# A change to a kernel

A Trainium2 kernel in raw Bass. Each change is traced through the code before it is run; then its result is given, and at the end why.

## The inputs

From the reference program:

~~~python
D_MODEL = 1024
BATCH = 1
SEQ = 256
DEPTH = 2
CHUNK = 64
Q_BLOCK = 128
HEAD_DIM = 64
EPS = 1e-6
ROPE_THETA = 500000.0
ROPE_DIMS = HEAD_DIM // 4
A_HEADS = 4
A_VDIM = 2 * HEAD_DIM
B_HEADS = 8
B_LEFT_CHUNKS = 8
B_BAND = (B_LEFT_CHUNKS + 1) * CHUNK
REL_CLIP = 128
C_HEADS = 8
BRANCH_WIDTH = 512
N_BRANCH = 3
PEER_HEADS = 8
N_KEYS = 128
N_EXPERTS = N_KEYS * N_KEYS
PEER_QDIM = 256
PEER_HALF = PEER_QDIM // 2
PEER_TOPK = 16
PEER_TOKEN_BLOCK = 128
A_QK_W = A_HEADS * 2 * HEAD_DIM
A_V_W = A_HEADS * A_VDIM
B_W = B_HEADS * HEAD_DIM
C_W = C_HEADS * HEAD_DIM
GATE_W = N_BRANCH * D_MODEL
SPLIT_SIZES = (A_QK_W, A_QK_W, A_V_W, B_W, B_W, B_W, C_W, C_W, C_W, GATE_W)
SPLIT_POINTS = tuple(int(v) for v in np.cumsum(SPLIT_SIZES)[:-1])
IN_COLS = sum(SPLIT_SIZES)
kernel_name = 'hybrid_diff_band_stickbreak_peer'
_drawn_inputs = setup_inputs
def setup_inputs(seed: int = 0) -> dict:
    key = jax.random.key(seed)
    ks = jax.random.split(key, 20)
    nrm = lambda k, shape, sc: jax.random.normal(k, shape, jnp.float32) * sc
    gain = lambda k, shape: 1.0 + 0.02 * jax.random.normal(k, shape, jnp.float32)
    return {
        'x': nrm(ks[0], (BATCH, SEQ, D_MODEL), 1.0),
        'norm1_g': gain(ks[1], (DEPTH, D_MODEL)),
        'w_in': nrm(ks[2], (DEPTH, D_MODEL, IN_COLS), D_MODEL ** -0.5),
        'a_qnorm_g': gain(ks[3], (DEPTH, HEAD_DIM)),
        'a_knorm_g': gain(ks[4], (DEPTH, HEAD_DIM)),
        'lam_q1': nrm(ks[5], (DEPTH, HEAD_DIM), 0.1),
        'lam_k1': nrm(ks[6], (DEPTH, HEAD_DIM), 0.1),
        'lam_q2': nrm(ks[7], (DEPTH, HEAD_DIM), 0.1),
        'lam_k2': nrm(ks[8], (DEPTH, HEAD_DIM), 0.1),
        'a_subln_g': gain(ks[9], (DEPTH, A_VDIM)),
        'b_qnorm_g': gain(ks[10], (DEPTH, HEAD_DIM)),
        'b_knorm_g': gain(ks[11], (DEPTH, HEAD_DIM)),
        'b_rel_bias': nrm(ks[12], (DEPTH, B_HEADS, 2 * REL_CLIP + 1), 0.1),
        'w_branch': nrm(ks[13], (DEPTH, N_BRANCH, BRANCH_WIDTH, D_MODEL), BRANCH_WIDTH ** -0.5),
        'w_out': nrm(ks[14], (DEPTH, D_MODEL, D_MODEL), D_MODEL ** -0.5),
        'norm2_g': gain(ks[15], (DEPTH, D_MODEL)),
        'peer_wq': nrm(ks[16], (DEPTH, D_MODEL, PEER_HEADS * PEER_QDIM), D_MODEL ** -0.5),
        'peer_subkeys': nrm(ks[17], (DEPTH, 2, PEER_HEADS, N_KEYS, PEER_HALF), PEER_HALF ** -0.5),
        'peer_u': nrm(ks[18], (DEPTH, N_EXPERTS, D_MODEL), D_MODEL ** -0.5),
        'peer_v': nrm(ks[19], (DEPTH, N_EXPERTS, D_MODEL), PEER_HEADS ** -0.5),
    }
def setup_inputs(seed=0):
    import zlib
    import numpy as np
    out = dict(_drawn_inputs(seed))
    spreads = {}
    factors = {'b_qnorm_g': 4.161, 'b_knorm_g': 4.197}
    for name, (base, spread) in spreads.items():
        noise = np.random.default_rng([zlib.crc32(name.encode()), seed]).standard_normal(out[name].shape)
        drawn = base * np.exp(spread * noise) if base else spread * noise
        out[name] = __import__('jax').numpy.asarray(drawn.astype(out[name].dtype))
    for name, factor in factors.items():
        out[name] = (out[name] * factor).astype(out[name].dtype)
    return out
~~~

## The kernel

This version passes the check below. Parts that the changes do not touch are left out, as marked.

~~~python
import math
from contextlib import ExitStack
import numpy as np
import concourse.bass as bass
from concourse import mybir
D, T, LAYERS = 1024, 256, 2
P = 128
TT = T // P
KC = D // P
HD = 64
A_HEADS, B_HEADS, C_HEADS = 4, 8, 8
PEER_HEADS, KEYS, TOPK = 8, 128, 16
REL = 128
SLOTS, SLOT = 4, 1024
N_QKV, N_GATE, N_BR, N_OUT, N_WQ = 36, 24, 12, 8, 16
N_STREAM = N_QKV + N_GATE + N_BR + N_OUT + N_WQ
PAIRS = KEYS // 2
EARLY = 20
LATE = PAIRS - EARLY
N_EARLY = 2 * EARLY
N_LAYER = N_STREAM + 4 * PAIRS
N_DVE = N_LAYER - N_EARLY
N_V = N_STREAM + 4 * LATE
ROUNDS = N_LAYER // SLOTS
N_USED = 27 + 12 + 6 + 8
UP_ORDER = (2, 1, 0)
EPS = 1e-6
SCALE = HD ** -0.5
NEG = -1e30
C_N1, C_N2, C_SUB, C_LAMI, C_OML, C_COS, C_SIN = 0, 8, 16, 17, 18, 19, 35
C_GAIN, C_LAM = 51, 307
N_PAR = 563
TOK, VV, QKT, GATE, YT, MRG, BIAS, SCR = 0, 6144, 9216, 15360, 21504, 24576, 26624, 28672
ROPE, LAMW, PAR, MASKS = MRG, MRG + 256, SCR + 3072, SCR + 3072 + 608
SRING, PTR, YSQ, YAN, UPT = 0, 1536, 2560, 3584, 4608
PQT, SSB, CAND, EQ, TOPV, TOPI, TOPF, BV, BP, PAB, PABF, BEST_D = (
# ... lines 37 to 39 left out
    def __init__(self, sem, per_layer, start=0):
        self.sem, self.per_layer, self.start = sem, per_layer, start
    def at(self, layer, n):
        return layer * self.per_layer + (self.start + n)
class Count:
    def __init__(self):
        self.n = 0
    def one(self, ins):
        self.n += 1
def build(nc, x_in, stream, w_u, w_v, subk, params, bias_in, out):
    F = mybir.dt.float32
    FR = mybir.dt.float32r
    U32 = mybir.dt.uint32
    ALU = mybir.AluOpType
    ACT = mybir.ActivationFunctionType
    AX = mybir.AxisListType
    ctx = ExitStack()
    with ctx:
        def sb(name, shape, dt=F):
            return ctx.enter_context(nc.sbuf_tensor(name, shape, dt))
        def sem(name):
            return ctx.enter_context(nc.semaphore(name))
        def overlay(*tensors):
            with ExitStack() as region:
                return [region.enter_context(nc.sbuf_tensor(n, shape, dt)) for n, shape, dt in tensors]
# ... lines 65 to 91 left out
        ps = ctx.enter_context(nc.psum_tensor("ps", [P, 8, 512], F))
        def view(off, *shape):
            n = int(np.prod(shape))
            v = arena[:, off:off + n]
            names = "abcd"[:len(shape)]
            if len(shape) == 1:
                return v
            spec = f"p ({' '.join(names)}) -> p {' '.join(names)}"
            return v.rearrange(spec, **dict(zip(names, shape)))
# ... lines 101 to 103 left out
        gates = view(GATE, 24, T)
# ... lines 105 to 133 left out
        G = view(0, KEYS, T)
# ... lines 135 to 163 left out
        proj_mm = Signal(sem("proj_mm"), 48)
        proj_ev = Signal(sem("proj_ev"), 48)
# ... lines 166 to 177 left out
        score_mm = Signal(sem("score_mm"), 16)
# ... lines 179 to 187 left out
        ya_normed = Signal(sem("ya_normed"), 2)
# ... lines 189 to 214 left out
        wgt_ready = Signal(sem("wgt_ready"), PAIRS, 2)
        v_mm = Signal(sem("v_mm"), PAIRS, 2)
        dve_chain, act_chain, pool_chain = sem("dve_chain"), sem("act_chain"), sem("pool_chain")
        dve_loop = sem("dve_loop")
        seen_sp, seen_dve, seen_pool, seen_pe = sem("seen_sp"), sem("seen_dve"), sem("seen_pool"), sem("seen_pe")
        stored = sem("stored")
        M_CT, M_G0, M_CZ, M_G4, M_G8, M_ABT = 18, 22, 26, 32, 36, 40
        def proj_bank(m):
            return m % 8 if m < 18 else (m - 18) % 4
        def gate_m(g):
            return (M_G0, M_G4, M_G8)[g // 4] + g % 4
        def used(n):
            if n < N_QKV:
                cb, k = n // 4, n % 4
                return (proj_mm, 2 * cb + 2) if k == 3 else (w_used, 3 * cb + k + 1)
# ... lines 230 to 234 left out
                return up_mm, n + 1
            n -= N_BR
            if n < N_OUT:
                return (wout_mm, 2 * (n // 4) + 2) if n % 4 == 3 else (w_used, 39 + 3 * (n // 4) + n % 4 + 1)
            n -= N_OUT
            return (pq_mm, n // 2 + 1) if n % 2 else (w_used, 45 + n // 2 + 1)
        SCORE_BANK = (2, 6)
        def by_head(i):
            return (i % 8) // 4, i % 4
        def c_heads(c):
            if c < 2:
                return 1, c, [c + 2 * j for j in range(4)]
            par_, g = (c - 2) % 2, (c - 2) // 2
            return 0, par_, [par_ + 4 * g, par_ + 4 * g + 2]
# ... lines 249 to 252 left out
            def load(layer, n, slot, source, early=False):
                if early:
                    sp.wait_ge(early_ready.sem, early_ready.at(layer, n))
                else:
                    sp.wait_ge(w_ready.sem, w_ready.at(layer, n))
                sp.sem_inc(seen_sp, 1)
                sp.dma_start(raw[:, slot, :], source).then_inc(w_loaded[slot].sem, 16)
# ... lines 260 to 265 left out
                def load_u(j, n, slot, early=False):
                    load(layer, n, slot, w_u[bass.ds(layer * KEYS + j, 1), :, :].rearrange("a p n -> p (a n)"), early)
                def load_v(j, n, slot):
                    load(layer, n, slot, w_v[bass.ds(layer, 1), :, bass.ds(j, 1), :].rearrange(
                        "a p b n -> p (a b n)"))
# ... lines 271 to 293 left out
        def _(pool):
            own = Count()
            def fill(t, value):
                own.one(nc.gpsimd.memset(t, value).then_inc(pool_chain, 1))
# ... lines 298 to 312 left out
            with pool.Fori(0, LAYERS) as layer:
# ... lines 314 to 322 left out
                def inverse_root(dst, src, count, wait_for, n, ready):
                    pool.wait_ge(wait_for.sem, wait_for.at(layer, n))
                    pool.sem_inc(seen_pool, 1)
                    own.one(nc.gpsimd.tensor_scalar(dst, src, 1.0 / count, EPS, ALU.mult, ALU.add).then_inc(pool_chain, 1))
                    pool.wait_ge(pool_chain, own.n)
                    nc.gpsimd.tensor_tensor(dst, dst, half_neg[:, 0:dst.shape[-1]], ALU.pow
                                            ).then_inc(ready.sem, 1)
# ... lines 330 to 333 left out
                nc.gpsimd.tensor_tensor(bias[:], bias[:],
                                        blockmask[:].unsqueeze(1).broadcast_to([P, B_HEADS, 2 * P]),
                                        ALU.add).then_inc(bias_ready.sem, 1)
                for i in range(8):
                    inverse_root(qk_rs[:, i, :], qk_ss[:, i, :], HD, ss_ready, i + 1, qkrs_ready)
# ... lines 339 to 359 left out
        def _(pe):
# ... lines 361 to 363 left out
            def product(out_, left, right, start, stop, group=False):
                mm(out_, left[0], right[0], start=start, stop=False, skip_group_check=group)
                mm(out_, left[0], right[1], start=False, stop=False, skip_group_check=group)
                return mm(out_, left[1], right[0], start=False, stop=stop, skip_group_check=group)
            pe.wait_ge(constants, 1)
            def transposes(dst, src, count):
                for q in range(count):
                    last = nc.tensor.transpose(dst[:, q * P:(q + 1) * P], src[:, q * P:(q + 1) * P], ident[:])
                return last
            with pe.Fori(0, LAYERS) as layer:
                def norm_transposes(which):
                    for n in range(4):
                        t, half = n // 2, n % 2
                        if half == 0:
                            pe.wait_ge(xs_ready.sem, xs_ready.at(layer, 2 * which + t + 1))
                        transposes(ps[:, n, :], xs[:, t, half * 512:(half + 1) * 512], 4
                                   ).then_inc(normT_mm.sem, 1)
                def by_token(lhs, bank, n0, signal, first_wait, lhs_wait=lambda k: None):
                    for k in range(4):
                        pe.wait_ge(w_ready.sem, w_ready.at(layer, n0 + k + 1))
                        lhs_wait(k)
                        for t in range(TT):
# ... lines 386 to 390 left out
                                               [w[:, (n0 + k) % SLOTS, kc * 512:(kc + 1) * 512] for w in (w_hi, w_lo)],
                                               start=(k == 0 and kc == 0), stop=(k == 3 and kc == 1))
                            if k == 3:
                                last.then_inc(signal.sem, 1)
                        if k < 3:
                            last.then_inc(w_used.sem, 1)
                def by_feature(bank, n0, signal):
                    for c2 in range(2):
                        pe.wait_ge(w_ready.sem, w_ready.at(layer, n0 + c2 + 1))
                        for kc in range(KC):
                            last = product(ps[:, bank, c2 * T:(c2 + 1) * T],
                                           [w[:, (n0 + c2) % SLOTS, kc * P:(kc + 1) * P] for w in (w_hi, w_lo)],
                                           [h[:, kc, :] for h in (hT_hi, hT_lo)], start=(kc == 0), stop=(kc == KC - 1))
                        last.then_inc((w_used if c2 == 0 else signal).sem, 1)
                norm_transposes(0)
                pe.wait_ge(hT_ready.sem, hT_ready.at(layer, 4))
                for cb in range(9):
                    def bank_free(t):
                        if 2 * cb + t >= 8:
                            pe.wait_ge(proj_ev.sem, proj_ev.at(layer, 2 * cb + t - 7))
                    by_token((hT_hi, hT_lo), lambda t: proj_bank(2 * cb + t), 4 * cb, proj_mm, bank_free)
                def feature_tile(m, ten, t):
                    transposes(ps[:, proj_bank(m), :], tok[:, ten, t, :], 4).then_inc(proj_mm.sem, 1)
                for r in range(4):
                    pe.wait_ge(proj_ev.sem, proj_ev.at(layer, 18))
                    feature_tile(M_CT + r, 4 + r // 2, r % 2)
                def gate_tiles(g0):
                    for g in range(g0, g0 + 4):
                        pe.wait_ge(proj_ev.sem, proj_ev.at(layer, gate_m(g) - 3))
                        by_feature(proj_bank(gate_m(g)), N_QKV + 2 * g, proj_mm)
                gate_tiles(0)
                for c in range(6):
                    kt, par_, heads = c_heads(c)
                    pe.wait_ge(proj_ev.sem, proj_ev.at(layer, M_CZ + c - 3))
                    n = (2 - kt) * P
                    for j, h in enumerate(heads):
                        rows = slice(64 * par_, 64 * par_ + 64)
                        last = mm(ps[:, proj_bank(M_CZ + c), j * n:(j + 1) * n],
                                  qkT[rows, 5, h // 2, kt * P:(kt + 1) * P], qkT[rows, 4, h // 2, kt * P:T],
                                  start=True, stop=True)
                    last.then_inc(proj_mm.sem, 1)
                gate_tiles(4)
                pe.wait_ge(masks_ready.sem, masks_ready.at(layer, 1))
# ... lines 434 to 439 left out
                    if kt == 0:
                        g = (c - 2) // 2
                        last = mm(ps[:, 4 + c % 2, :].rearrange("p (h q) -> p h q", h=2)[:, :, P:T], ones,
                                  ce[:, par_, 2 * g * P:(2 * g + 2) * P].rearrange("p (h q) -> p h q", h=2),
                                  start=False, stop=True)
                    last.then_inc(later_mm.sem, 1)
                gate_tiles(8)
                for r in range(8):
                    pe.wait_ge(proj_ev.sem, proj_ev.at(layer, M_ABT + r - 3))
                    pe.wait_ge(qk_normed.sem, qk_normed.at(layer, r + 1))
                    feature_tile(M_ABT + r, r // 2, r % 2)
                pe.wait_ge(a_ready.sem, a_ready.at(layer, 6))
                for o in range(2):
# ... lines 453 to 460 left out
                    last.then_inc(cout_mm.sem, 1)
                def score(i):
                    t, ch = by_head(i)
                    q_, k_ = (0, 1) if i < 8 else (2, 3)
                    for c in range(2):
                        rows = slice(64 * c, 64 * c + 64)
                        last = mm(ps[:, SCORE_BANK[i % 2] + c, 0:(t + 1) * P],
                                  qkT[rows, q_, ch, t * P:(t + 1) * P], qkT[rows, k_, ch, 0:(t + 1) * P],
                                  start=True, stop=True)
                    last.then_inc(score_mm.sem, 1)
                def prob_transposes(i):
                    t, _ = by_head(i)
                    pe.wait_ge(prob_ready.sem, prob_ready.at(layer, i + 1))
                    if i >= 2:
                        pe.wait_ge(probT_ready.sem, probT_ready.at(layer, i - 1))
                    elif i == 0:
                        pe.wait_ge(yc_ready.sem, yc_ready.at(layer, 2))
                    for c in range(1 if i < 8 else 2):
                        last = transposes(ps[:, 4 + i % 2, c * (t + 1) * P:(c + 1) * (t + 1) * P],
                                          sring[:, i % 3, c, :], t + 1)
                    last.then_inc(probT_mm.sem, 1)
                def mix(i):
                    t, ch = by_head(i)
                    pe.wait_ge(probT_ready.sem, probT_ready.at(layer, i + 1))
                    if i >= 8 and ch == 0:
                        pe.wait_ge(ya_normed.sem, ya_normed.at(layer, t + 1))
                    if i < 8:
                        for kt in range(t + 1):
                            last = mm(ps[:, t, ch * P:(ch + 1) * P], ptr[:, i % 2, kt * P:(kt + 1) * P],
                                      vals[:, 0, kt, ch * P:(ch + 1) * P], start=(kt == 0), stop=(kt == t))
                    else:
                        for c in range(2):
                            h = 2 * ch + c
                            for kt in range(t + 1):
                                at = (c * (t + 1) + kt) * P
                                last = mm(ps[64 * c:64 * c + 64, t, ch * P:(ch + 1) * P],
                                          vals[:, 1, kt, h * HD:(h + 1) * HD], ptr[:, i % 2, at:at + P],
                                          start=(kt == 0), stop=(kt == t))
                    last.then_inc(mix_mm.sem, 1)
                pe.wait_ge(proj_ev.sem, proj_ev.at(layer, 48))
                score(0)
                score(1)
                for i in range(16):
                    prob_transposes(i)
                    if i + 2 < 16:
                        score(i + 2)
                    if i:
                        mix(i - 1)
                mix(15)
                pe.wait_ge(probT_ready.sem, probT_ready.at(layer, 16))
                for t in range(TT):
                    pe.wait_ge(ya_normed.sem, ya_normed.at(layer, t + 1))
                    transposes(ps[:, 4 + t, :], yan[:, t, :], 4).then_inc(yaT_mm.sem, 1)
                pe.wait_ge(yb_ready.sem, yb_ready.at(layer, 2))
                for u in range(12):
# ... lines 516 to 578 left out
                def hidden(p, k, slot, n):
                    pe.wait_ge(gelu_ready.sem, gelu_ready.at(layer, p - 1))
                    for e in range(2):
                        pe.wait_ge(w_ready.sem, w_ready.at(layer, n + (e + 1)))
                        for kc in range(KC):
                            last = product(ps[:, k, e * T:(e + 1) * T],
                                           [w[:, slot + e, kc * P:(kc + 1) * P] for w in (w_hi, w_lo)],
                                           [h[:, kc, :] for h in (hT_hi, hT_lo)], start=(kc == 0), stop=(kc == KC - 1))
                    last.then_inc(h_mm.sem, 1)
                def expert_out(p, k, slot, n, final=False):
                    pe.wait_ge(wgt_ready.sem, wgt_ready.at(layer, p + 1))
                    for e in range(2):
                        pe.wait_ge(w_ready.sem, w_ready.at(layer, n + (e + 1)))
                        for t in range(TT):
                            for half in range(2):
                                last = product(ps[:, 4 + 2 * t + half, :],
                                               [w[:, k, e * T + t * P:e * T + (t + 1) * P] for w in (wgt_hi, wgt_lo)],
                                               [w[:, slot + e, half * 512:(half + 1) * 512] for w in (w_hi, w_lo)],
                                               start=False, stop=(final and e == 1), group=True)
                    last.then_inc(v_mm.sem, 1)
                def u_and_v(p, k):
                    hidden(p + 1, 1 - k, 2, p * 4 + (N_STREAM + 2))
                    expert_out(p, k, 0, p * 4 + (N_STREAM + 4))
# ... lines 602 to 614 left out
        def _(act):
# ... lines 616 to 621 left out
            with act.Fori(0, LAYERS) as layer:
# ... lines 623 to 625 left out
                act.dma_start(bias[:].rearrange("p a b -> p (a b)"),
                              bias_in[bass.ds(layer, 1), :, :].rearrange("a p n -> p (a n)")).then_inc(bias_loaded.sem, 16)
                def split(n):
                    if n < SLOTS:
                        act.wait_ge(v_mm.sem, v_mm.at(layer, n // 2 - 1))
                    else:
                        sig, count = used(n - SLOTS)
                        act.wait_ge(sig.sem, sig.at(layer, count))
                    w = w_loaded[n % SLOTS]
                    act.wait_ge(w.sem, w.at(layer, 16 * (n // SLOTS + 1)))
                    f(w_hi[:, n % SLOTS, :], raw[:, n % SLOTS, :], ACT.Copy).then_inc(hi_ready.sem, 1)
                def square_sums():
                    for t in range(TT):
                        f(nsq[:, t, :], x[:, t, :], ACT.Square, accum_out=ssq[:, t:t + 1]
                          ).then_inc(squared.sem, 1)
# ... lines 641 to 648 left out
                for m in range(18):
                    cb, t = m // 2, m % 2
                    if t == 0:
                        for k in range(4):
                            split(4 * cb + k + SLOTS)
                    act.wait_ge(proj_mm.sem, proj_mm.at(layer, m + 1))
                    if cb in normed:
                        f(sq[:, 2 * normed[cb] + t, :], ps[:, proj_bank(m), :], ACT.Square
                          ).then_inc(sq_ready.sem, 1)
                    f(where[cb][:, t, :], ps[:, proj_bank(m), :], ACT.Copy).then_inc(proj_ev.sem, 1)
                def take_feature_tile(m, ten, t):
                    act.wait_ge(proj_mm.sem, proj_mm.at(layer, m + 1))
                    f(qkT[:, ten, :, t * P:(t + 1) * P], ps[:, proj_bank(m), :].rearrange("p (a b) -> p a b", a=4),
                      ACT.Copy).then_inc(proj_ev.sem, 1)
                def take_gates(g0):
                    for g in range(g0, g0 + 4):
                        for k in range(2):
                            split(N_QKV + 2 * g + k + SLOTS)
                        act.wait_ge(proj_mm.sem, proj_mm.at(layer, gate_m(g) + 1))
                        f(gates[:, 2 * g:2 * g + 2, :], ps[:, proj_bank(gate_m(g)), :].rearrange(
                            "p (a b) -> p a b", a=2), ACT.Copy).then_inc(proj_ev.sem, 1)
                for r in range(4):
                    take_feature_tile(M_CT + r, 4 + r // 2, r % 2)
                take_gates(0)
                for c in range(6):
                    act.wait_ge(proj_mm.sem, proj_mm.at(layer, M_CZ + c + 1))
                    own.one(f(ce[:, c, :], ps[:, proj_bank(M_CZ + c), :], ACT.Abs, scale=SCALE).then_inc(act_chain, 1))
                    f(cz[:, c, :], ps[:, proj_bank(M_CZ + c), :], ACT.Copy, scale=SCALE
                      ).then_inc(proj_ev.sem, 1)
                act.wait_ge(act_chain, own.n)
                for i in range(2):
# ... lines 680 to 682 left out
                    f(ce[:, 3 * i:3 * i + 3, :], ce[:, 3 * i:3 * i + 3, :], ACT.Ln, bias=1.0
                      ).then_inc(logs_ready.sem, 1)
                take_gates(4)
                for c in range(6):
                    act.wait_ge(loga_ready.sem, loga_ready.at(layer, c + 1))
                    f(cz[:, c, :], cz[:, c, :], ACT.Exp).then_inc(a_exp.sem, 1)
                take_gates(8)
                act.wait_ge(ss_ready.sem, ss_ready.at(layer, 8))
                for r in range(8):
                    take_feature_tile(M_ABT + r, r // 2, r % 2)
                for o in range(2):
                    act.wait_ge(cout_mm.sem, cout_mm.at(layer, o + 1))
                    f(yT[:, 2, 2 * o:2 * o + 2, :], ps[:, 4 + o, :].rearrange("p (a b) -> p a b", a=2),
                      ACT.Copy).then_inc(yc_ready.sem, 1)
                def take_probT(i):
                    t, _ = by_head(i)
                    n = (1 if i < 8 else 2) * (t + 1) * P
                    act.wait_ge(probT_mm.sem, probT_mm.at(layer, i + 1))
                    if i >= 2:
                        act.wait_ge(mix_mm.sem, mix_mm.at(layer, i - 1))
                    f(ptr[:, i % 2, 0:n], ps[:, 4 + i % 2, 0:n], ACT.Copy).then_inc(probT_ready.sem, 1)
                def take_yb(t):
                    act.wait_ge(mix_mm.sem, mix_mm.at(layer, 12 + 4 * t))
                    f(yT[:, 1, :, t * P:(t + 1) * P], ps[:, t, :].rearrange("p (a b) -> p a b", a=4), ACT.Copy
                      ).then_inc(yb_ready.sem, 1)
                for i in range(16):
                    t, _ = by_head(i)
                    act.wait_ge(smax_ready.sem, smax_ready.at(layer, i + 1))
                    for c in range(2):
                        s = sring[:, i % 3, c, 0:(t + 1) * P]
                        last = f(s, s, ACT.Exp, bias=nmax[:, i, c:c + 1], accum_out=rsum[:, i, c:c + 1])
                    last.then_inc(exp_ready.sem, 1)
                    if i:
                        take_probT(i - 1)
                    if i in (5, 9):
                        t = (i - 5) // 4
                        act.wait_ge(mix_mm.sem, mix_mm.at(layer, 4 * (t + 1)))
                        f(ysq[:, t, :], ps[:, t, :], ACT.Square).then_inc(ya_sq.sem, 1)
                    if i == 14:
                        take_yb(0)
                act.dma_start(subT[:].rearrange("p a b -> p (a b)"),
# ... lines 724 to 726 left out
                take_yb(1)
                act.wait_ge(proj_ev.sem, proj_ev.at(layer, 48))
                for b in UP_ORDER:
                    f(gates[:, 8 * b:8 * b + 8, :], gates[:, 8 * b:8 * b + 8, :], ACT.Sigmoid
# ... lines 731 to 735 left out
                def split_e(slot, rnd, sig, count):
                    act.wait_ge(sig.sem, sig.at(layer, count))
                    act.wait_ge(w_loaded[slot].sem, w_loaded[slot].at(layer, rnd * 16 + 16))
                    f(w_hi[:, slot, :], raw[:, slot, :], ACT.Copy).then_inc(hi_ready.sem, 1)
                for n in range(N_WQ // 2):
                    if n < 6:
# ... lines 742 to 747 left out
                    f(pqT[:, 2 * n:2 * n + 2, :], ps[:, 4 + n % 4, :].rearrange("p (a b) -> p a b", a=2),
                      ACT.Copy).then_inc(pq_ready.sem, 1)
                for n in range(8):
                    act.wait_ge(s_mm.sem, s_mm.at(layer, n + 1))
                    f(scores[:, n // 4, (n % 4) * 4:(n % 4) * 4 + 4, :],
                      ps[:, n, :].rearrange("p (a b) -> p a b", a=4), ACT.Copy).then_inc(s_ready.sem, 1)
                def early_pair(q, k, rnd, first=False):
                    for e in range(2):
                        sig, count = used(N_STREAM - 2 + e) if first else (early_mm, q)
                        split_e(2 * (1 - k) + e, rnd, sig, count)
                    act.wait_ge(early_mm.sem, early_mm.at(layer, q + 1))
                    f(G[:, bass.ds(q * 2 + 2 * LATE, 2), :] if not first else G[:, 2 * LATE:2 * LATE + 2, :],
                      ps[:, 2 + k, :].rearrange("p (a b) -> p a b", a=2), ACT.Gelu).then_inc(early_gelu.sem, 1)
                def early_pairs(q0, count):
                    with act.Fori(0, count // 2) as r:
                        for k in range(2):
                            early_pair(r * 2 + (q0 + k), 1 - k, r + (N_STREAM // SLOTS + (q0 + k + 1) // 2))
                def exponents(t):
                    act.wait_ge(best_ready.sem, best_ready.at(layer, t + 1))
                    f(bd[:, t, :], bd[:, t, :], ACT.Exp).then_inc(best_exp.sem, 1)
# ... lines 768 to 777 left out
                for t in range(TT):
                    act.wait_ge(rtT_mm.sem, rtT_mm.at(layer, t + 1))
                    f(route[:, :, t * P:(t + 1) * P], ps[:, t, 0:3 * P].rearrange("p (a b) -> p a b", a=3),
                      ACT.Copy).then_inc(route_ready.sem, 1)
                with act.Fori(0, T // 16) as it:
                    for b in range(4):
# ... lines 784 to 790 left out
                FIRST = (N_STREAM + N_EARLY) // SLOTS
                def experts(p, k, first=False):
                    rnd = p + FIRST
                    for e in range(2):
                        sig, count = (early_mm, EARLY) if first else (h_mm, p + 1)
                        split_e(2 + e, rnd, sig, count)
                    act.wait_ge(h_mm.sem, h_mm.at(layer, p + 1))
                    act.wait_ge(wgt_ready.sem, wgt_ready.at(layer, p - 1))
                    f(act_h[:, k, :], ps[:, k, :], ACT.Gelu).then_inc(gelu_ready.sem, 1)
                    for e in range(2):
                        sig, count = (h_mm, 1) if first else (v_mm, p)
                        split_e(e, rnd + 1, sig, count)
# ... lines 803 to 819 left out
        def _(dve):
# ... lines 821 to 826 left out
            with dve.Fori(0, LAYERS) as layer:
                def split(n):
                    for i in n:
                        dve.wait_ge(hi_ready.sem, hi_ready.at(layer, i + 1))
                        v.tensor_tensor(w_lo[:, i % SLOTS, :], raw[:, i % SLOTS, :],
                                        w_hi[:, i % SLOTS, :].bitcast(F), ALU.subtract).then_inc(w_ready.sem, 1)
# ... lines 833 to 862 left out
                dve.wait_ge(dve_chain, own.n)
                v.tensor_reduce(lam[:, 0:2], lam_w[:], AX.X, ALU.add).then_inc(lam_sum.sem, 1)
                dve.wait_ge(lam_exp.sem, lam_exp.at(layer, 1))
                own.one(v.tensor_tensor(lam[:, 4:5], lam[:, 2:3], lam[:, 3:4], ALU.subtract).then_inc(dve_chain, 1))
                dve.wait_ge(dve_chain, own.n)
                own.one(v.tensor_scalar(lam[:, 5:6], lam[:, 4:5], par[:, C_LAMI:C_LAMI + 1], -1.0,
                                        ALU.add, ALU.mult).then_inc(dve_chain, 1))
                def head_sums(i):
                    dve.wait_ge(sq_ready.sem, sq_ready.at(layer, i + 1))
                    v.tensor_reduce(qk_ss[:, i, :], sq[:, i, :].rearrange("p (h d) -> p h d", h=8), AX.X, ALU.add
                                    ).then_inc(ss_ready.sem, 1)
                evacuated = [1, 2, 3, 4, 7, 8, 9, 10]
                def head_norm(i):
                    ten, t = i // 2, i % 2
                    z = tok[:, ten, t, :].rearrange("p (h d) -> p h d", h=8)
                    dve.wait_ge(qkrs_ready.sem, qkrs_ready.at(layer, i + 1))
                    dve.wait_ge(proj_ev.sem, proj_ev.at(layer, evacuated[i]))
                    own.one(v.tensor_tensor(z, z, qk_rs[:, i, :].unsqueeze(2).broadcast_to([P, 8, HD]), ALU.mult).then_inc(dve_chain, 1))
                    dve.wait_ge(dve_chain, own.n)
                    gain = par[:, C_GAIN + HD * ten:C_GAIN + HD * (ten + 1)]
                    last = v.tensor_tensor(z, z, gain.unsqueeze(1).broadcast_to([P, 8, HD]), ALU.mult)
                    if ten < 2:
# ... lines 885 to 890 left out
                        for j, col in enumerate((C_COS, C_SIN)):
                            tab = par[:, col + 8 * t:col + 8 * t + 8]
                            own.one(v.tensor_tensor(rope_t[:, j, :, :].rearrange("p h (a d) -> p h a d", a=2), pair,
                                                      tab.unsqueeze(1).unsqueeze(1).broadcast_to([P, 8, 2, 8]),
                                                      ALU.mult).then_inc(dve_chain, 1))
                        dve.wait_ge(dve_chain, own.n)
                        v.tensor_tensor(z[:, :, 0:8], rope_t[:, 0, :, 0:8], rope_t[:, 1, :, 8:16], ALU.subtract)
# ... lines 898 to 912 left out
                for i in range(2):
# ... lines 914 to 922 left out
                    own.one(v.scalar_tensor_tensor(out=flat, in0=ctmp[:].rearrange("p a b -> p (a b)"), scalar=-1.0,
                                                     in1=flat, op0=ALU.mult, op1=ALU.subtract).then_inc(dve_chain, 1))
                    dve.wait_ge(dve_chain, own.n)
                    own.one(v.tensor_tensor(zflat, zflat, flat, ALU.add).then_inc(dve_chain, 1))
                    dve.wait_ge(dve_chain, own.n)
                    if i == 0:
# ... lines 929 to 944 left out
                for c in range(6):
                    dve.wait_ge(a_exp.sem, a_exp.at(layer, c + 1))
                    n = P if c < 2 else T
                    blocks = cz[:, c, :].rearrange("p (h q) -> p h q", q=n)[:, :, 0:P]
                    v.tensor_tensor(blocks, blocks, strict.unsqueeze(1).broadcast_to([P, 512 // n, P]), ALU.mult
                                    ).then_inc(a_ready.sem, 1)
                split(range(N_QKV + 16 + SLOTS, N_QKV + 24 + SLOTS))
                dve.wait_ge(bias_ready.sem, bias_ready.at(layer, 1))
                dve.sem_inc(seen_dve, 1)
                def score_max(i):
                    t, ch = by_head(i)
                    n, off = (t + 1) * P, (1 - t) * P
                    s = sring[:, i % 3, :, 0:n]
                    if i >= 3:
                        dve.wait_ge(probT_mm.sem, probT_mm.at(layer, i - 2))
                    dve.wait_ge(score_mm.sem, score_mm.at(layer, i + 1))
                    add = (blockmask[:, off:off + n].unsqueeze(1).broadcast_to([P, 2, n]) if i < 8
                           else bias[:, 2 * ch:2 * ch + 2, off:off + n])
                    own.one(v.scalar_tensor_tensor(out=s, in0=ps[:, SCORE_BANK[i % 2]:SCORE_BANK[i % 2] + 2, 0:n],
                                                     scalar=SCALE, in1=add, op0=ALU.mult, op1=ALU.add).then_inc(dve_chain, 1))
                    dve.wait_ge(dve_chain, own.n)
                    v.tensor_reduce(nmax[:, i, :], s, AX.X, ALU.max, negate=True).then_inc(smax_ready.sem, 1)
                def probabilities(i):
                    t, _ = by_head(i)
                    s = [sring[:, i % 3, c, 0:(t + 1) * P] for c in range(2)]
                    dve.wait_ge(exp_ready.sem, exp_ready.at(layer, i + 1))
                    own.one(v.reciprocal(rinv[:, i, :], rsum[:, i, :]).then_inc(dve_chain, 1))
                    dve.wait_ge(dve_chain, own.n)
                    if i < 8:
                        own.one(v.tensor_scalar(rinv[:, i, 1:2], rinv[:, i, 1:2], lam[:, 5:6], None, ALU.mult).then_inc(dve_chain, 1))
                        own.one(v.tensor_scalar(s[0], s[0], rinv[:, i, 0:1], None, ALU.mult).then_inc(dve_chain, 1))
                        dve.wait_ge(dve_chain, own.n)
                        last = v.scalar_tensor_tensor(out=s[0], in0=s[1], scalar=rinv[:, i, 1:2], in1=s[0],
                                                      op0=ALU.mult, op1=ALU.add)
                    else:
                        v.tensor_scalar(s[0], s[0], rinv[:, i, 0:1], None, ALU.mult)
                        last = v.tensor_scalar(s[1], s[1], rinv[:, i, 1:2], None, ALU.mult)
                    last.then_inc(prob_ready.sem, 1)
                def ya_sums(t):
                    dve.wait_ge(ya_sq.sem, ya_sq.at(layer, t + 1))
                    v.tensor_reduce(ya_ss[:, t, :], ysq[:, t, :].rearrange("p (h d) -> p h d", h=4), AX.X, ALU.add
                                    ).then_inc(ya_ssr.sem, 1)
                def ya_norm(t):
                    dve.wait_ge(ya_rsr.sem, ya_rsr.at(layer, t + 1))
                    v.tensor_tensor(yan[:, t, :].rearrange("p (h d) -> p h d", h=4),
                                    ps[:, t, :].rearrange("p (h d) -> p h d", h=4),
                                    ya_rs[:, t, :].unsqueeze(2).broadcast_to([P, 4, P]), ALU.mult
                                    ).then_inc(ya_normed.sem, 1)
                score_max(0)
                score_max(1)
                for i in range(16):
                    probabilities(i)
                    if i + 2 < 16:
                        score_max(i + 2)
                    if i in (5, 9):
                        ya_sums((i - 5) // 4)
                    if i in (6, 10):
                        ya_norm((i - 6) // 4)
                for t in range(TT):
                    dve.wait_ge(yaT_mm.sem, yaT_mm.at(layer, t + 1))
                    v.tensor_scalar(yT[:, 0, :, t * P:(t + 1) * P], ps[:, 4 + t, :].rearrange("p (a b) -> p a b", a=4),
# ... lines 1006 to 1013 left out
                for u in range(12):
# ... lines 1015 to 1022 left out
                    v.tensor_tensor(dst, ps[:, u % 4, :].rearrange("p (a b) -> p a b", a=2),
                                    gates[:, 8 * b + d0:8 * b + d0 + 2, :], ALU.mult).then_inc(up_taken.sem, 1)
                    if u >= 4:
                        dve.wait_ge(up_taken.sem, up_taken.at(layer, u + 1))
                        dve.wait_ge(dve_chain, own.n)
                        own.one(v.tensor_tensor(part, part, dst, ALU.add).then_inc(dve_chain, 1))
                    if u >= 8:
                        hi, lo = m_hi[:, d0:d0 + 2, :], m_lo[:, d0:d0 + 2, :]
# ... lines 1031 to 1036 left out
                for n in range(4):
                    c, t = n // 2, n % 2
                    dve.wait_ge(wout_mm.sem, wout_mm.at(layer, n + 1))
                    v.tensor_tensor(x[:, t, c * 512:(c + 1) * 512], x[:, t, c * 512:(c + 1) * 512],
                                    ps[:, 4 + n, :], ALU.add).then_inc(x_mid.sem, 1)
                norm(1)
                for n in range(12):
# ... lines 1044 to 1060 left out
                def choose(t):
# ... lines 1062 to 1067 left out
                    own.one(v.tensor_tensor(cand[:], halves[:, :, 0, :].unsqueeze(3).broadcast_to([P, 8, 16, 16]),
                                              halves[:, :, 1, :].unsqueeze(2).broadcast_to([P, 8, 16, 16]), ALU.add).then_inc(dve_chain, 1))
                    dve.wait_ge(dve_chain, own.n)
                    top([cand[:, h, :, :].rearrange("p a b -> p (a b)") for h in range(8)],
# ... lines 1072 to 1094 left out
                def weights(t):
                    dve.wait_ge(best_exp.sem, best_exp.at(layer, t + 1))
                    if t:
                        dve.wait_ge(rt_ready.sem, rt_ready.at(layer, t))
                    own.one(v.tensor_reduce(gsum[:], bd[:, t, :].rearrange("p (h k) -> p h k", h=8), AX.X, ALU.add).then_inc(dve_chain, 1))
                    dve.wait_ge(dve_chain, own.n)
                    own.one(v.reciprocal(ginv[:], gsum[:]).then_inc(dve_chain, 1))
                    dve.wait_ge(dve_chain, own.n)
                    v.tensor_tensor(rt_tok[:, t, 2, :].rearrange("p (h k) -> p h k", h=8),
                                    bd[:, t, :].rearrange("p (h k) -> p h k", h=8),
                                    ginv[:].unsqueeze(2).broadcast_to([P, 8, 16]), ALU.mult
                                    ).then_inc(rt_ready.sem, 1)
# ... lines 1107 to 1127 left out
                def split_e(n, slot):
                    dve.wait_ge(hi_ready.sem, hi_ready.at(layer, n + (N_EARLY + 1)))
                    v.tensor_tensor(w_lo[:, slot, :], raw[:, slot, :], w_hi[:, slot, :].bitcast(F), ALU.subtract
                                    ).then_inc(w_ready.sem, 1)
                def weigh(p, k, at):
                    dve.wait_ge(gelu_ready.sem, gelu_ready.at(layer, p + 1))
                    a = act_h[:, k, :].rearrange("p (a b) -> p a b", a=2)
                    v.tensor_tensor(a, a, G[:, at, :], ALU.mult).then_inc(dve_loop, 1)
                    dve.wait_ge(dve_loop, 1)
                    dve.sem_inc(seen_dve, 1)
                    dve.wait_ge(v_mm.sem, v_mm.at(layer, p - 1))
                    v.tensor_copy(wgt_hi[:, k, :], act_h[:, k, :]).then_inc(dve_loop, 1)
                    dve.wait_ge(dve_loop, 2)
                    dve.sem_clear(dve_loop)
                    v.tensor_tensor(wgt_lo[:, k, :], act_h[:, k, :], wgt_hi[:, k, :].bitcast(F), ALU.subtract
                                    ).then_inc(wgt_ready.sem, 1)
                def experts(p, k, at):
                    for e in range(2):
                        split_e(p * 4 + (N_STREAM + 2 + e), 2 + e)
                    weigh(p, k, at)
                    for e in range(2):
                        split_e(p * 4 + (N_STREAM + 4 + e), e)
# ... lines 1150 to 1181 left out
def kernel(x, norm1_g, w_in, a_qnorm_g, a_knorm_g, lam_q1, lam_k1, lam_q2, lam_k2, a_subln_g, b_qnorm_g,
# ... lines 1183 to 1185 left out
    L = LAYERS
    f32 = np.float32
    def arr(a):
        return np.asarray(a)
    def chunk_pairs(w, blocks):
        return w.reshape(L, 4, 2, P, blocks, 512).transpose(0, 4, 1, 3, 2, 5).reshape(L, 4 * blocks, P, SLOT)
    def columns(w):
        n = w.shape[-1] // P
        return w.reshape(L, KC, P, n, P).transpose(0, 3, 2, 1, 4).reshape(L, n, P, SLOT)
# ... lines 1195 to 1205 left out
    def everywhere(a):
        return np.broadcast_to(a[:, None, :], (L, P, a.shape[-1]))
# ... lines 1208 to 1211 left out
    def table(a):
        return np.broadcast_to(a.astype(f32).reshape(TT, P, 8).transpose(1, 0, 2).reshape(1, P, 16), (L, P, 16))
# ... lines 1214 to 1229 left out
    args = [nc.dram_tensor(k, a.shape, mybir.dt.from_np(a.dtype), kind="ExternalInput").ap()
            for k, a in arrays.items()]
    out = nc.dram_tensor("out_0", (P, TT, D), mybir.dt.float32, kind="ExternalOutput").ap()
# ... lines 1233 to 1236 left out
~~~

## The check

Each version is built for the chip and then run in the instruction-level simulator with its race detector on. The run must end, and the outputs must be finite and agree with the reference within bounds. A version can fail by a data race, a semaphore race, a deadlock, NaN or inf, wrong values, a read of memory that it has not written, or a refusal by the build. The simulator fills memory that was never written with NaN and refuses most reads of bytes that still belong to an earlier tile.

## Change 1, to the kernel above

~~~diff
--- before.py
+++ after.py
@@ -218,8 +218,10 @@
         dve_loop = sem("dve_loop")
         seen_sp, seen_dve, seen_pool, seen_pe = sem("seen_sp"), sem("seen_dve"), sem("seen_pool"), sem("seen_pe")
         stored = sem("stored")
-        M_CT, M_G0, M_CZ, M_G4, M_G8, M_ABT = 18, 22, 26, 32, 36, 40
+        M_CT, M_G0, M_CZ, M_G4, M_ABT, M_G8 = 18, 22, 26, 32, 36, 44
         def proj_bank(m):
+            if m >= M_G8:
+                return 6 + m % 2
             return m % 8 if m < 18 else (m - 18) % 4
         def gate_m(g):
             return (M_G0, M_G4, M_G8)[g // 4] + g % 4
@@ -238,7 +240,7 @@
                 return (wout_mm, 2 * (n // 4) + 2) if n % 4 == 3 else (w_used, 39 + 3 * (n // 4) + n % 4 + 1)
             n -= N_OUT
             return (pq_mm, n // 2 + 1) if n % 2 else (w_used, 45 + n // 2 + 1)
-        SCORE_BANK = (2, 6)
+        AB_GATE_SLOTS = 8
         def by_head(i):
             return (i % 8) // 4, i % 4
         def c_heads(c):
@@ -394,8 +396,8 @@
                                 last.then_inc(signal.sem, 1)
                         if k < 3:
                             last.then_inc(w_used.sem, 1)
-                def by_feature(bank, n0, signal):
-                    for c2 in range(2):
+                def by_feature(bank, n0, signal, parts=(0, 1)):
+                    for c2 in parts:
                         pe.wait_ge(w_ready.sem, w_ready.at(layer, n0 + c2 + 1))
                         for kc in range(KC):
                             last = product(ps[:, bank, c2 * T:(c2 + 1) * T],
@@ -443,7 +445,6 @@
                                   ce[:, par_, 2 * g * P:(2 * g + 2) * P].rearrange("p (h q) -> p h q", h=2),
                                   start=False, stop=True)
                     last.then_inc(later_mm.sem, 1)
-                gate_tiles(8)
                 for r in range(8):
                     pe.wait_ge(proj_ev.sem, proj_ev.at(layer, M_ABT + r - 3))
                     pe.wait_ge(qk_normed.sem, qk_normed.at(layer, r + 1))
@@ -464,7 +465,7 @@
                     q_, k_ = (0, 1) if i < 8 else (2, 3)
                     for c in range(2):
                         rows = slice(64 * c, 64 * c + 64)
-                        last = mm(ps[:, SCORE_BANK[i % 2] + c, 0:(t + 1) * P],
+                        last = mm(ps[:, 2 + i % 2, c * T:c * T + (t + 1) * P],
                                   qkT[rows, q_, ch, t * P:(t + 1) * P], qkT[rows, k_, ch, 0:(t + 1) * P],
                                   start=True, stop=True)
                     last.then_inc(score_mm.sem, 1)
@@ -497,7 +498,7 @@
                                           vals[:, 1, kt, h * HD:(h + 1) * HD], ptr[:, i % 2, at:at + P],
                                           start=(kt == 0), stop=(kt == t))
                     last.then_inc(mix_mm.sem, 1)
-                pe.wait_ge(proj_ev.sem, proj_ev.at(layer, 48))
+                pe.wait_ge(proj_ev.sem, proj_ev.at(layer, 44))
                 score(0)
                 score(1)
                 for i in range(16):
@@ -506,6 +507,11 @@
                         score(i + 2)
                     if i:
                         mix(i - 1)
+                    if i < AB_GATE_SLOTS:
+                        g, c2 = 8 + i // 2, i % 2
+                        if i >= 4 and c2 == 0:
+                            pe.wait_ge(proj_ev.sem, proj_ev.at(layer, gate_m(g) - 1))
+                        by_feature(proj_bank(gate_m(g)), N_QKV + 2 * g, proj_mm, (c2,))
                 mix(15)
                 pe.wait_ge(probT_ready.sem, probT_ready.at(layer, 16))
                 for t in range(TT):
@@ -660,13 +666,15 @@
                     act.wait_ge(proj_mm.sem, proj_mm.at(layer, m + 1))
                     f(qkT[:, ten, :, t * P:(t + 1) * P], ps[:, proj_bank(m), :].rearrange("p (a b) -> p a b", a=4),
                       ACT.Copy).then_inc(proj_ev.sem, 1)
+                def take_gate(g):
+                    act.wait_ge(proj_mm.sem, proj_mm.at(layer, gate_m(g) + 1))
+                    f(gates[:, 2 * g:2 * g + 2, :], ps[:, proj_bank(gate_m(g)), :].rearrange(
+                        "p (a b) -> p a b", a=2), ACT.Copy).then_inc(proj_ev.sem, 1)
                 def take_gates(g0):
                     for g in range(g0, g0 + 4):
                         for k in range(2):
                             split(N_QKV + 2 * g + k + SLOTS)
-                        act.wait_ge(proj_mm.sem, proj_mm.at(layer, gate_m(g) + 1))
-                        f(gates[:, 2 * g:2 * g + 2, :], ps[:, proj_bank(gate_m(g)), :].rearrange(
-                            "p (a b) -> p a b", a=2), ACT.Copy).then_inc(proj_ev.sem, 1)
+                        take_gate(g)
                 for r in range(4):
                     take_feature_tile(M_CT + r, 4 + r // 2, r % 2)
                 take_gates(0)
@@ -686,7 +694,6 @@
                 for c in range(6):
                     act.wait_ge(loga_ready.sem, loga_ready.at(layer, c + 1))
                     f(cz[:, c, :], cz[:, c, :], ACT.Exp).then_inc(a_exp.sem, 1)
-                take_gates(8)
                 act.wait_ge(ss_ready.sem, ss_ready.at(layer, 8))
                 for r in range(8):
                     take_feature_tile(M_ABT + r, r // 2, r % 2)
@@ -714,6 +721,10 @@
                     last.then_inc(exp_ready.sem, 1)
                     if i:
                         take_probT(i - 1)
+                    if 1 <= i <= AB_GATE_SLOTS:
+                        split(N_QKV + 16 + i - 1 + SLOTS)
+                        if i % 2 == 0:
+                            take_gate(8 + i // 2 - 1)
                     if i in (5, 9):
                         t = (i - 5) // 4
                         act.wait_ge(mix_mm.sem, mix_mm.at(layer, 4 * (t + 1)))
@@ -948,7 +959,6 @@
                     blocks = cz[:, c, :].rearrange("p (h q) -> p h q", q=n)[:, :, 0:P]
                     v.tensor_tensor(blocks, blocks, strict.unsqueeze(1).broadcast_to([P, 512 // n, P]), ALU.mult
                                     ).then_inc(a_ready.sem, 1)
-                split(range(N_QKV + 16 + SLOTS, N_QKV + 24 + SLOTS))
                 dve.wait_ge(bias_ready.sem, bias_ready.at(layer, 1))
                 dve.sem_inc(seen_dve, 1)
                 def score_max(i):
@@ -960,8 +970,8 @@
                     dve.wait_ge(score_mm.sem, score_mm.at(layer, i + 1))
                     add = (blockmask[:, off:off + n].unsqueeze(1).broadcast_to([P, 2, n]) if i < 8
                            else bias[:, 2 * ch:2 * ch + 2, off:off + n])
-                    own.one(v.scalar_tensor_tensor(out=s, in0=ps[:, SCORE_BANK[i % 2]:SCORE_BANK[i % 2] + 2, 0:n],
-                                                     scalar=SCALE, in1=add, op0=ALU.mult, op1=ALU.add).then_inc(dve_chain, 1))
+                    own.one(v.scalar_tensor_tensor(out=s, in0=ps[:, 2 + i % 2, :].rearrange(
+                                                         "p (c n) -> p c n", c=2)[:, :, 0:n], scalar=SCALE, in1=add, op0=ALU.mult, op1=ALU.add).then_inc(dve_chain, 1))
                     dve.wait_ge(dve_chain, own.n)
                     v.tensor_reduce(nmax[:, i, :], s, AX.X, ALU.max, negate=True).then_inc(smax_ready.sem, 1)
                 def probabilities(i):
@@ -996,6 +1006,8 @@
                     probabilities(i)
                     if i + 2 < 16:
                         score_max(i + 2)
+                    if 2 <= i < 2 + AB_GATE_SLOTS:
+                        split((N_QKV + 16 + i - 2 + SLOTS,))
                     if i in (5, 9):
                         ya_sums((i - 5) // 4)
                     if i in (6, 10):
~~~

### Trace

1. The diff, hunk by hunk.
- Constants: `M_ABT` becomes 36, `M_G8` 44; `proj_bank(m)` gives banks 6 and 7 for m ≥ 44.
- `SCORE_BANK` goes; `AB_GATE_SLOTS = 8` is added.
- `by_feature` gains `parts`.
- PE: `gate_tiles(8)` is removed before the feature tiles.
- PE `score`: both halves c go to bank `2 + i % 2`, columns `c * T` onward.
- PE: the wait on `proj_ev` before the scores drops from 48 to 44.
- PE loop: half a gate tile per trip for i < 8 (`w_ready`, `w_used`, `proj_mm`, `proj_ev`, banks 6, 7).
- ACT: `take_gate` is factored out; `take_gates(8)` is removed; the loop gains `split` and `take_gate` for i = 1..8.
- DVE: the block split 56..63 is removed; `score_max` reads one bank as `[2, 256]`; one split per trip for i = 2..9.

2. The score matmuls. For i = 0: t = 0, c = 0 writes `ps[:, 2, 0:128]` from `qkT[0:64, ...]`; c = 1 writes `ps[:, 2, 256:384]` from `qkT[64:128, ...]`. For i = 5: t = 1, bank 3, columns 0:256 and 256:512. For i = 15: bank 3 likewise. The size fits: 512 fp32 is one bank. DVE's view `"p (c n) -> p c n", c=2` puts half c at column 256c, and `[:, :, 0:n]` covers exactly the written columns. Addressing agrees.

3. Does the second `start=True` damage the first half? The Trainium skill, "PSUM — Partial Sum Buffer", states that a first matmul clears the written-bits of the bank, not the data. Each half is one matmul with `start=True, stop=True` and nothing accumulates later, so the first half's data stays. This suspicion closes.

4. Are the two matmuls allowed in one bank at once? `rows = slice(64 * c, 64 * c + 64)` starts both operands at partition 0 for c = 0 and at partition 64 for c = 1, with K = 64. The Trainium skill, "TensorE: Matmul & The Clock Gate", states that the operands' start partition picks the row tile and that matmuls in distinct row groups run concurrently, starting a few nanoseconds apart; in-order start and end does not keep them from overlapping. Both outputs have M = 128 (`qkT[rows, q_, ch, t * P:(t + 1) * P]`), so both cover all four quadrants. Before the change, `SCORE_BANK[i % 2] + c` gave each row tile its own bank: 2 and 3, or 6 and 7. After it both target bank `2 + i % 2`. Inside the loop `for c in range(2)` there is no wait and no increment; only `last.then_inc(score_mm.sem, 1)` follows the second. The PSUM page of step 3 also states that different row tiles cannot access one bank at the same time, that software must synchronise them, and that such a pair raises the collision error. The C-head code shows the same design: each `c` uses one `par_`, so one row tile per bank. The finding: `score(0)` issues two unordered writes from row tiles 0 and 64 into bank 2, at disjoint columns, and all 16 scores of each layer repeat it.

5. Renumbered projection counts. PE increments `proj_mm` in the order 18, 4, 4, 6, 4, then 8 feature tiles (m = 36..43), then gates 8..11 (m = 44..47): 48, matching `Signal(sem("proj_mm"), 48)`. ACT's `proj_ev` follows the same order. Feature tile r waits `proj_ev` at 33 + r; m = 36 uses bank (36 − 18) % 4 = 2, last used by m = 32, whose evacuation is count 33. Closed. The wait at 44 means m = 43 is evacuated, so all of `qkT` is written and banks 0..3 are free.

6. Waits removed with `gate_tiles(8)`: `proj_ev` 33..36 and `w_ready` 53..60. The first return as the feature tiles' waits; the second return inside `by_feature` in the loop. With `take_gates(8)` go the `proj_mm` and `split` waits, which move into ACT's loop. `used` for the gate range is left out, so whether it follows `gate_m` cannot be read.

7. Gate banks. g = 8, 9, 10, 11 give m = 44..47, banks 6, 7, 6, 7. At i = 4, g = 10 waits `proj_ev` at 45, the evacuation of m = 44; at i = 6 it waits 46, that of m = 45. Both are right. The last earlier users of banks 6 and 7 are m = 14 and 15, evacuated at counts 15 and 16, below 44. Each half's `start=(kc == 0)` opens a group that finishes before the other half starts, and no other printed matmul in the loop touches those banks. ACT reads a bank only after `proj_mm` at `gate_m(g) + 1`, signalled by c2 = 1.

8. Weight stream, tested for a cycle. PE trip i needs `w_ready` 53 + i, weight 52 + i. Splits up to weight 55 are done by `take_gates(4)` (36 + 14 + 1 + 4 = 55). Trip 4 needs weight 56: ACT splits it at its trip 1, after its slot was used by PE trip 0; DVE splits it at its trip 2, after `probabilities(2)` and `score_max(4)`. `score_max(4)` needs `score(4)`, issued in PE trip 2, and `probT_mm` 2, from PE trip 1. Trip 7 needs weight 59: ACT trip 4 waits for PE's gate half of trip 3, DVE trip 5 needs `score(7)` from PE trip 5. In reverse, PE's `prob_transposes(i)` needs ACT's exp of trip i, which follows ACT's trip i − 1 split, needing PE trip i − 2. `take_gate(8)` at ACT trip 2 needs PE trip 1; `take_gate(11)` at trip 8 needs PE trip 7. Every wait points to an earlier trip. The loads come from the SP queue after `w_ready` of the slot's previous weight, already met. No cycle appears in the printed lines.

9. Score bank reuse. `score(i + 2)` rewrites bank `2 + i % 2` after `prob_ready` i + 1, which DVE raises after `score_max(i)` has completed through `dve_chain`. `score_max(i + 1)` reads the other bank. That ordering holds.

10. Late writes to `gates` (15360..21504). `gates[:, 16:24]` spans 19456..21504 and is now written during the attention loop; the sigmoid waits `proj_ev` 48. The overlay offsets of `ce`, `cz` and `sring` are left out; the writes come later than before, which cannot precede an old occupant's last use.

11. Weighing. Counts, bank reuse and the weight stream close. The one fault standing is step 4: two row tiles writing one PSUM bank with nothing between them, met at `score(0)` of layer 0 on every schedule. The arithmetic itself would be right in a sequential model, so the expected failure is a PSUM bank conflict reported as a race. A deadlock through the unseen part of `used` ranks lower and would come after `score(0)`. The forecast is a failure by bank conflict.

Verdict before the run: it fails with a data race (chance of passing: 17 in 100).

### Result

The version failed with a data race.

~~~text
PsumBankConflict: PSUM bank conflict (core 0): PE WRITE(ps) and the earlier PE WRITE(ps) both use PSUM bank 2, partitions 0-31, and nothing orders them: the earlier instruction is PE instruction #923 and engine PE is only synchronized with PE instructions through #906. PSUM collision: two Tensor Engine matmuls from different row tiles (stationary operands at SBUF partitions 0 and 64, tiling mode 64x128) write the same PSUM bank quadrant (partitions 0-127 and 0-127) without ordering. The PE array runs different row tiles of one tiling mode concurrently; on trn2 this is NRT error 1004 (PSUM_COLLISION) at 4 or more fp32 columns per matmul and silently wrong sums at 1-2 columns.
Prior Instruction I-1978 :  PE Matmult wait:S[proj_ev]>=R[PE_tmp_1975] out=[dt.float32@ps_set+1024:[[4096, 128], [1, 128]]] in=[dt.float32@arena_set+10240:[[32768, 64], [1, 128]], dt.float32@arena_set+9216:[[32768, 64], [1, 128]]] start_tensor_calc=True stop_tensor_calc=True tile_size=(64, 128) tile_position=(0, 0) 
Current Instruction I-1979 :  PE Matmult out=[dt.float32@ps_set+1280:[[4096, 128], [1, 128]]] in=[dt.float32@arena_set+2107392:[[32768, 64], [1, 128]], dt.float32@arena_set+2106368:[[32768, 64], [1, 128]]] start_tensor_calc=True stop_tensor_calc=True tile_size=(64, 128) tile_position=(64, 0)  update:S[score_mm]++1
~~~

## Trying a fix

Step 4 found this. The message's I-1978 and I-1979 are `score(0)`'s halves: `ps_set+1024` and `+1280` lie in bank 2, row tiles (0, 0) and (64, 0). With banks 6 and 7 holding gates, the halves need a completion wait between them; the single bank can stay.

~~~diff
--- before.py
+++ after.py
@@ -177,4 +177,5 @@
         yc_ready = Signal(sem("yc_ready"), 2)
         score_mm = Signal(sem("score_mm"), 16)
+        score_half = Signal(sem("score_half"), 16)
         smax_ready = Signal(sem("smax_ready"), 16)
         exp_ready = Signal(sem("exp_ready"), 16)
@@ -469,4 +470,7 @@
                                   qkT[rows, q_, ch, t * P:(t + 1) * P], qkT[rows, k_, ch, 0:(t + 1) * P],
                                   start=True, stop=True)
+                        if c == 0:
+                            last.then_inc(score_half.sem, 1)
+                            pe.wait_ge(score_half.sem, score_half.at(layer, i + 1))
                     last.then_inc(score_mm.sem, 1)
                 def prob_transposes(i):
~~~

Each layer makes 16 increments of `score_half`, and half 1 starts only after half 0 has completed. PE alone raises and awaits the count, and every later increment follows the wait, so neither a cycle nor a semaphore race arises from it. Reuse of banks 2 and 3 stays guarded by `prob_ready`. The remaining risk is a hidden fault in the moved gate stream, in left-out `used` lines or overlays, or a limit on semaphores; a pass is likelier. Chance of passing: 85 in 100.

The patched version passed the check.

The pass confirms that a completion wait between the halves orders the pair; the patched version was not run on a chip. It cures the fault and keeps the change, giving up the overlap of the two row tiles. "The halves need a completion wait" is too strong: `ps[:, 2 + c, ...]` would separate the row tiles too, if the other head's `score_max` reads were ordered. No other printed place shows the slip.

## Why change 1 failed

The rule is stated by the Trainium skill, "PSUM — Partial Sum Buffer": different row tiles must not access one bank at the same time, and software must order them. Before the change, `SCORE_BANK[i % 2] + c` protected this unwaited pair with one bank per row tile.

A chip would be harmed: these matmuls write at least 128 fp32 columns each, and from 4 columns the skill page reports error 1004.

The trace in hindsight. Step 4 decided it, with the right cause, bank and pair, on the columns that step 2 computed.

Steps 6 and 8 rested on left-out lines (the gate range of `used`, the load call sites). Step 10 rested on left-out overlay lines and argued only about earlier occupants of `gates[:, 16:24]`. It also called the offset of `sring` left out, although the constant `SRING` = 0 is printed; the line that uses it is not. Step 8's "Every wait points to an earlier trip" is too strong: `prob_transposes(i)` waits for `probabilities(i)`, and so for ACT's exp of the same trip, as that step itself notes. These same-trip waits close no cycle, because that exp follows only ACT's trip i − 1 and a `score_max(i)` issued before DVE's trip i. The failing run settles only that nothing hangs before `score(0)`. The patched version keeps the banks, the counts and the gate stream of steps 5 to 9 and ran to the end, so the deadlock that step 11 ranked lower did not appear there.

To carry over. When a change packs two matmul outputs into one PSUM bank to free others, compare the start partitions of their operands. Different row tiles of one tiling mode writing the same quadrants need separate banks, or a wait or an explicit drain between them, even at disjoint columns.
